# A change to a kernel

A Trainium2 kernel in raw Bass. Each change is traced through the code before it is run; then its result is given, and at the end why.

## The inputs

From the reference program:

~~~python
D_MODEL = 1024
BATCH = 1
SEQ = 256
DEPTH = 1
GRID_W = 64
CTX_LEN = 256
EPS = 1e-6
N_MOD = 6
D_HY = 512
HY_ORDER = 2
HY_BANDS = 16
HY_EMB = 1 + 2 * HY_BANDS
HY_FFN = 64
HY_DECAY_TARGET = 1e-2
HY_FAST_PCT = 0.3
HY_SLOW_PCT = 1.5
NA_HEADS = 8
HEAD_DIM = 64
D_NA = NA_HEADS * HEAD_DIM
WIN_ROWS = 8
WIN_COLS = 16
ROPE_THETA = 10000.0
NEG_INF = -1e30
PEER_HEADS = 8
PEER_N_KEYS = 128
PEER_N_EXPERTS = PEER_N_KEYS * PEER_N_KEYS
PEER_TOPK = 16
PEER_D_KEY = 256
PEER_D_HALF = PEER_D_KEY // 2
PEER_BLOCK = 128
COL_HY = 0
COL_Q = COL_HY + 3 * D_HY
COL_K = COL_Q + D_NA
COL_V = COL_K + D_NA
COL_G_HY = COL_V + D_NA
COL_G_NA = COL_G_HY + D_MODEL
N_PROJ = COL_G_NA + D_MODEL
DEPTH_2 = 2
N_HEADS = 8
HEAD_DIM_2 = 128
N_KV_HEADS = 2
Q_PER_KV = N_HEADS // N_KV_HEADS
ATTN_WIDTH = N_HEADS * HEAD_DIM_2
KV_WIDTH = N_KV_HEADS * HEAD_DIM_2
IDX_HEADS = 8
IDX_DIM = 64
TOPK_MAX = 256
Q_BLOCK = 128
ROPE_THETA_2 = 500000.0
ROPE_FRACTION = 4
SSD_EXPAND = 2
SSD_HEAD_DIM = 64
def setup_inputs(seed=0):
    out = dict(first_inputs(seed))
    for name, value in second_inputs(seed + 1).items():
        if name != "x":
            out[name + "_2"] = value
    return out
def setup_inputs(seed=0):
    import zlib
    import numpy as np
    out = dict(_drawn_inputs(seed))
    spreads = {}
    factors = {'q_norm_g': 5.428,
     'k_norm_g': 4.98,
     'na_rpb': 13.408,
     'ssd_conv_b_2': 4.934,
     'ssd_norm_w_2': 3.517,
     'ffn_conv_b_2': 5.364,
     'norm_final_w_2': 8.05,
     'hy_sin_freq': 3.373,
     'norm_ffn_w_2': 4.513}
    for name, (base, spread) in spreads.items():
        noise = np.random.default_rng([zlib.crc32(name.encode()), seed]).standard_normal(out[name].shape)
        drawn = base * np.exp(spread * noise) if base else spread * noise
        out[name] = jnp.asarray(drawn.astype(out[name].dtype))
    for name, factor in factors.items():
        out[name] = (out[name] * factor).astype(out[name].dtype)
    return out
~~~

## The kernel

This version passes the check below. Parts that the changes do not touch are left out, as marked.

~~~python
import math
from contextlib import ExitStack
import numpy as np
import concourse.bass as bass
from concourse import mybir
from concourse.alu_op_type import AluOpType as ALU
ACT = mybir.ActivationFunctionType
F32 = mybir.dt.float32
F32R = mybir.dt.float32r
I32 = mybir.dt.int32
U32 = mybir.dt.uint32
AX = mybir.AxisListType.X
P = 128
SEQ, D = 256, 1024
TT = SEQ // P
KD = D // P
# ... lines 17 to 19 left out
D_HY, NA_HEADS, HD = 512, 8, 64
HY_T = D_HY // P
BANDS, FFN_HY = 16, 64
GRID_W, WIN_COLS, WIN_ROWS = 64, 16, 8
# ... lines 24 to 29 left out
FFN = 2816
FT = FFN // P
CHUNK = 1024
RING = 6
SPLIT_RING = 4
GLU_RING = 8
# ... lines 36 to 40 left out
def chunked(w, nk, nn):
    K, N = w.shape
# ... lines 43 to 75 left out
def hyena_constants():
    L = SEQ
# ... lines 78 to 98 left out
    tt = np.linspace(0.0, 1.0, L, dtype=np.float32)[:, None]
# ... lines 100 to 114 left out
def lay_out(i):
# ... lines 116 to 154 left out
    col = np.arange(GRID_W)
    dr = r[None, :] - r[:, None] + WIN_ROWS - 1
    dc = np.clip(col[None, :] - col[:, None], -(WIN_COLS - 1), WIN_COLS - 1) + WIN_COLS - 1
    bias = i["na_rpb"][0][:, dr[:, None, :, None], dc[None, :, None, :]].reshape(NA_HEADS, TT, P, SEQ)
# ... lines 159 to 185 left out
    up = i["ffn_w_up_2"].reshape(LAYERS, D, 2, FT // 2, 2 * P).transpose(0, 1, 3, 2, 4).reshape(LAYERS, D, 2 * FFN)
# ... lines 187 to 191 left out
    bank, before, held, r = {}, {}, [0] * BANKS, 0
# ... lines 193 to 199 left out
        bank[(name, i)], before[(name, i)] = b, held[b]
        held[b] += 1
    return bank, before
def psum_order():
    g = []
    add = lambda name, n=1: g.extend((name, i) for i in range(n))
    def ada(ch):
        g.append(("ada", ch))
        if ch >= 1:
            g.append(("adaT", ch - 1))
    for i in range(3):
        ada(i), g.append(("mlp", i))
    ada(3), add("filter", 8), g.append(("adaT", 3)), add("absum", 2)
# ... lines 213 to 222 left out
    for h in range(NA_HEADS + 1):
        if h < NA_HEADS:
            g.extend([("nas", 2 * h), ("nas", 2 * h + 1)])
        if h >= 1:
# ... lines 227 to 234 stand in the diff
        add(L + "hT", KD), add(L + "qkv", 8), add(L + "small", 2), add(L + "xbc", 24)
        add(L + "qT", 10), add(L + "qiT", 5), add(L + "is", 6)
        g.extend([(L + "z", n) for n in range(4)])
        for t in range(TT):
            banks = range(2 * t, 4 * t + 2)
            g.extend([(L + "s", b) for b in banks] + [(L + "z", 4 + 2 * t), (L + "z", 5 + 2 * t)])
            if t == 0:
                g.append((L + "acs", 0))
# ... lines 243 to 252 left out
        i = SSD_G * TT
        g.extend([(L + "y", i - 1), (L + "yo", i - 1)])
        add(L + "pa", 4), add(L + "yT", 16), add(L + "ps", 4)
# ... lines 256 to 262 stand in the diff
        for j in range(n):
            a, b = groups(j)
            for k in range(k_parts):
                ends = k == k_parts - 1
                w.append((name, l, first + j * k_parts + k, width, turn[(out, b)] + 1 if ends else turn[(out, a)],
                          ends, split))
    def features(name, out, n, l=None):
        w.extend((name, l, j, CHUNK, turn[(out, j)] + 1, True, True) for j in range(n))
    two = lambda j: (2 * j, 2 * j + 1)
    rows("w_ada", "ada", ADA_FIRST, lambda j: (j, j), split=False)
    features("w_in_hy", "zhy", 12)
    rows("w_in", "zqkv", 3, lambda j: ((0, 1), (2, 5), (6, 9))[j])
    for h in range(1, NA_HEADS + 1):
        for k in range(2):
            kp, c = 2 * ((h - 1) % 2) + k, (h - 1) // 2
            done = turn[("nap", 2 * h - 2)] if kp < 2 else turn[("gate", 2 * c)] if kp == 2 else turn[("gate", 2 * c + 1)] + 1
            w.append(("w_in", None, 12 + 4 * c + kp, CHUNK, done, kp == 3, True))
        w.extend(("w_adaT", None, DOTS_PER_HEAD * (h - 1) + i, CHUNK, turn[("nao", h - 1)] + 1, True, False)
                 for i in range(DOTS_PER_HEAD))
# ... lines 282 to 288 stand in the diff
        rows("w2_small", L + "small", 1, two, 1, l=l, width=8 * 104)
        features("w2_xbc", L + "xbc", 24, l)
        rows("w2_z", L + "z", 4, two, l=l)
        rows("w2_g", L + "gate", 4, two, l=l)
        rows("w2_pa", L + "pa", 2, two, l=l)
        rows("w2_ps", L + "ps", 2, two, 8, l=l)
        rows("w2_o", L + "wo", 2, two, l=l)
        for c in range(FT // 2 + 1):
            if c < FT // 2:
                w.extend(("w2_up", l, 4 * c + m, CHUNK, turn[(L + "up", 4 * c + m)] + 1, True, True) for m in range(4))
            for k in range(2 * c - 2, 2 * c):
                if k >= 0:
                    last = k == FT - 1
                    done = ("dn", 3) if last else ("dn", 0) if c == FT // 2 else ("up", 4 * c + 3)
                    w.append(("w2_dn", l, k, CHUNK, turn[(L + done[0], done[1])] + (done != ("dn", 0)), last, True))
    return w
class Progress:
    def __init__(self, eng, steps):
        self.eng, self.steps, self.n, self.last = eng, steps, 0, None
    def done(self, ins):
        self.n += 1
        ins.then_inc(self.steps, 1)
        self.last = (self.steps, self.n)
    def reaches(self, ins, sem, value):
        ins.then_inc(sem, 1)
        self.last = (sem, value)
    def settle(self):
        self.eng.wait_ge(*self.last)
def build(nc, d, where, out):
    ctx = ExitStack()
    sb = lambda n, cols, rows=P, dt=F32: ctx.enter_context(nc.sbuf_tensor(n, [rows, cols], dt))
    order = psum_order()
    turn = {g: n for n, g in enumerate(order)}
    assert len(turn) == len(order)
    bank_of, before_of = psum_banks(order)
    wplan = weight_order(turn)
    split_chunks = [c for c, w in enumerate(wplan) if w[6]]
    split_turn = {c: n for n, c in enumerate(split_chunks)}
# ... lines 327 to 329 left out
    wring = ctx.enter_context(nc.sbuf_tensor("wring", [P, RING, CHUNK], F32))
    with nc.sbuf_tensor("pair_rows", [P, 4 * SPLIT_RING * CHUNK], F32) as pair_rows:
        pass
    w_hi = ctx.enter_context(nc.sbuf_tensor("w_hi", [P, SPLIT_RING, CHUNK], F32R))
    w_lo = ctx.enter_context(nc.sbuf_tensor("w_lo", [P, SPLIT_RING, CHUNK], F32R))
    a_hi = ctx.enter_context(nc.sbuf_tensor("a_hi", [P, 2 * KD, SEQ], F32R))
    a_lo = ctx.enter_context(nc.sbuf_tensor("a_lo", [P, 2 * KD, SEQ], F32R))
# ... lines 337 to 340 left out
    dve_junk = sb("dve_junk", D)
    small = sb("small_values", 1024)
    ARENA = 24520
    arena = sb("arena", ARENA)
# ... lines 345 to 348 left out
    def V(name, j=0, n=1):
        a, _ = where["cols"][name]
        return cols[:, a + j:a + j + n]
# ... lines 352 to 362 left out
    ident, upto, ones, zeros = K("ident"), K("upto"), K("ones"), K("causal")[:, 0:P]
# ... lines 364 to 380 left out
    ada_sum = sm(968, ADA_DOTS)
    ada_col = sm(28, 64)[:, 32:64]
    sems = {}
    def S(name):
        if name not in sems:
            sems[name] = ctx.enter_context(nc.semaphore(name))
        return sems[name]
    psum_filled = S("psum_filled")
    bank_read = [S(f"bank_read{b}") for b in range(BANKS)]
    weights_in = [S(f"weights_in{r}") for r in range(RING)]
    second_block = [w[0] for w in wplan].index("w2_qkv")
# ... lines 392 to 397 stand in the diff
            return S("ada_dots"), dot_turn[c] + 1
        return (psum_filled, wplan[c][4]) if wplan[c][5] else (weights_used, inner_turn[c] + 1)
    class SplitStream:
        def __init__(self, step):
            self.step, self.n = step, 0
        def before(self, n):
            while self.n < len(split_chunks):
                c = split_chunks[self.n]
                freed = [c - RING]
                if self.n >= SPLIT_RING:
                    freed.append(split_chunks[self.n - SPLIT_RING])
                if max(wplan[f][4] for f in freed) > n or (c >= second_block and n <= turn[("acc", 3)]):
                    break
                self.step(self.n, c)
                self.n += 1
    streams = {}
    def due(eng, name, i):
        if id(eng) in streams:
            streams[id(eng)].before(turn[(name, i)])
    def bank(name, i):
        return psum[:, bank_of[(name, i)], :]
    def wait_filled(eng, name, i):
        due(eng, name, i)
        eng.wait_ge(psum_filled, turn[(name, i)] + 1)
    def read_value(name, i):
        return bank_read[bank_of[(name, i)]], before_of[(name, i)] + 1
    def wait_read(eng, name, i):
        due(eng, name, i)
        eng.wait_ge(*read_value(name, i))
# ... lines 427 to 429 left out
    A_G = A_K + 5120
# ... lines 431 to 443 left out
    G = area(A_G, 2, D)
    A_F = A_R + hyw_n
    filt = area(A_F, 2, 4, 512)
    A_FT = A_F + 4096
# ... lines 448 to 452 left out
    xs = area(A_FT + 2048, TT, D)
# ... lines 454 to 468 left out
    HY_AT, NA_AT = KD, KD + HY_T
# ... lines 470 to 509 left out
    def pair(n):
        s_ = n % PAIRS
        if s_ < 4:
            return area(s_ * PAIR, PAIR)
        if s_ < 7:
            return wring_rows[:, (s_ - 4) * PAIR:(s_ - 3) * PAIR]
        if s_ < 8:
            return area(A_S + 6144, PAIR)
        return pair_rows[:, (s_ - 8) * PAIR:(s_ - 7) * PAIR]
# ... lines 519 to 539 left out
    AT_AT = KD
# ... lines 541 to 551 left out
    GLU_AT = KD
    conv_o = area(5632, 8, SEQ)
# ... lines 554 to 558 left out
    def index_heads(b_):
        if b_ < 2:
            return 0, P, list(range(b_, IDX_HEADS, 2))
        first = 4 * ((b_ - 2) // 2) + b_ % 2
        return 1, SEQ, [first, first + 2]
# ... lines 564 to 566 left out
    def row_b(name, a, n):
        return d[name][0:1, a:a + n].to_broadcast([P, n])
    block = ctx.enter_context(nc.Block())
    def finish(sp):
        sp.wait_ge(S("out_ready"), 2)
        sp.dma_start(out, x[:]).then_inc(S("out_stored"), 16)
        sp.wait_ge(S("out_stored"), 16)
    @block.sync
    def _(sp):
        sp.dma_start(consts[:], d["consts"]).then_inc(S("consts_in"), 16)
        sp.dma_start(x[:], d["x"].rearrange("p (a b) -> p a b", b=D)).then_inc(S("x_in"), 16)
        for c, (name, l, i, n, *_) in enumerate(wplan):
            if second_block <= c < second_block + RING:
# ... lines 580 to 586 stand in the diff
            sp.dma_start(wring[:, c % RING, 0:n], src).then_inc(weights_in[c % RING], 16)
        finish(sp)
    @block.tensor
    def _(pe):
        state = {"turn": 0, "chunk": 0}
        def open_(name, i, early=False):
            if not early:
                assert turn[(name, i)] == state["turn"], (name, i, order[state["turn"]])
                state["turn"] += 1
            if before_of[(name, i)]:
                pe.wait_ge(bank_read[bank_of[(name, i)]], before_of[(name, i)])
            return bank(name, i)
        def close(ins):
            ins.then_inc(psum_filled, 1)
        def take(name, l=None):
# ... lines 602 to 604 left out
            assert wplan[c][:2] == (name, l), (wplan[c], name, l)
            state["chunk"] += 1
            if c not in split_turn:
# ... lines 608 to 614 stand in the diff
            ins.then_inc(weights_used, 1)
        mm = lambda o, a, b, start, stop: nc.tensor.matmul(o, a, b, start=start, stop=stop, skip_group_check=True)
        def product(o, w_part, a_part, k0, nk, lhs_is_a, start, stop):
            for k in range(nk):
                pairs = ((w_hi, a_hi), (w_lo, a_hi), (w_hi, a_lo))
                if not lhs_is_a:
                    pairs = ((w_hi, a_hi), (w_hi, a_lo), (w_lo, a_hi))
                for p_, (wt, at_) in enumerate(pairs):
                    w_, a_ = w_part(wt, k), a_part(at_, k0 + k)
                    m = mm(o, a_ if lhs_is_a else w_, w_ if lhs_is_a else a_, start and k == 0 and p_ == 0,
                           stop and k == nk - 1 and p_ == 2)
            return m
        def rows_mm(o, a0, nk, t, w, n, start=True, stop=True, at=0):
            W = w[0].shape[-1] // nk
            part = lambda wt, k: w[wt is w_lo][:, k * W + at:k * W + at + n]
            return product(o, part, lambda at_, k: at_[:, k, t * P:(t + 1) * P], a0, nk, True, start, stop)
        def columns_of_rows(name, l, outs, srcs, k_parts=4, nk=2, before=None):
            o = [open_(*g) for g in outs]
# ... lines 633 to 642 left out
        def feature_mm(name, l, out_, i):
            w = take(name, l)
            o = open_(out_, i)
            part = lambda wt, k: w[wt is w_lo][:, k * P:(k + 1) * P]
# ... lines 647 to 718 left out
        for m_ in range(12):
# ... lines 720 to 765 left out
        def na_out(h):
# ... lines 767 to 776 left out
            close(m)
        gate_banks = []
        def half_gates(h):
            c, part = (h - 1) // 2, (h - 1) % 2
            if part == 0:
                gate_banks[:] = [open_("gate", 2 * c + t, early=True) for t in range(TT)]
            for kp in (2 * part, 2 * part + 1):
                w = take("w_in")
                for t in range(TT):
                    m = rows_mm(gate_banks[t], 2 * kp, 2, t, w, 512, kp == 0, kp == 3)
                    if kp == 3:
                        close(m)
                if kp < 3:
                    chunk_used(m)
            if part:
                state["turn"] += TT
        for h in range(NA_HEADS + 1):
            if h < NA_HEADS:
                na_scores(h)
# ... lines 796 to 801 stand in the diff
        for n, (name, at_) in enumerate((("w_hy_out", HY_AT), ("w_na_out", NA_AT))):
            for half in range(2):
                g = 4 * n + 2 * half
                columns_of_rows(name, None, [("mix", g), ("mix", g + 1)], [at_, at_], 2)
        pe.wait_ge(S("merged"), 1)
        for k in range(KD):
# ... lines 808 to 819 stand in the diff
        for k in range(KD):
            transposes("hfT", k, [xs[:, t, tile(k)] for t in range(TT)])
        for k in range(KD):
            wait_read(pe, "hfT", k)
        for t in range(TT):
            for half in range(2):
                transposes("hfrow", 2 * t + half, [modT[2][:, 4 * half + j, tile(t)] for j in range(4)])
        pe.wait_ge(S("modulated_lo"), 3 * KD)
        for m_ in range(16):
            feature_mm("w_pq", None, "pq", m_)
        pe.wait_ge(S("keys_in"), 16)
        for m_ in range(16):
            wait_read(pe, "pq", m_)
        for t in range(TT):
            for q_ in range(4):
                o = open_("ps", 4 * t + q_)
# ... lines 836 to 845 stand in the diff
                    n = TOPK * g + j
# ... lines 847 to 856 stand in the diff
            for k in range(KD):
                transposes(L + "hT", k, [xs[:, t, tile(k)] for t in range(TT)])
            for k in range(KD):
# ... lines 860 to 863 left out
            for t in range(TT):
                close(rows_mm(open_(L + "small", t)[:, 0:104], 0, KD, t, w, 104))
# ... lines 866 to 890 left out
            for t in range(TT):
# ... lines 892 to 907 left out
                for b_ in range(2 * t + 2):
                    kt, half = b_ // 2, b_ % 2
# ... lines 910 to 975 left out
                transposes(L + "mT", k, [merged2[:, t, tile(k)] for t in range(TT)])
            for k in range(KD):
                wait_read(pe, L + "mT", k)
# ... lines 979 to 986 left out
            for c in range(FT // 2 + 1):
# ... lines 988 to 990 left out
                for k in range(2 * c - 2, 2 * c) if c else ():
                    w = take("w2_dn", l)
                    pe.wait_ge(S("glu_ready"), FT * l + k + 1)
# ... lines 994 to 1002 left out
    def _(act):
        a = Progress(act, S("scalar_steps"))
        A = nc.scalar.activation
# ... lines 1006 to 1008 left out
        def weights_high(n, c):
            act.wait_ge(weights_in[c % RING], 16 * (c // RING + 1))
            if n >= SPLIT_RING:
                act.wait_ge(*used(split_chunks[n - SPLIT_RING]))
            if second_block <= c < second_block + SPLIT_RING:
                act.wait_ge(S("pair_used"), split_freed(n % SPLIT_RING * CHUNK))
            width = wplan[c][3]
            a.reaches(A(w_hi[:, n % SPLIT_RING, 0:width], wring[:, c % RING, 0:width], ACT.Copy), hi_ready, n + 1)
        streams[id(act)] = SplitStream(weights_high)
# ... lines 1018 to 1020 left out
        def read_out(name, i, out_, in_, func=ACT.Copy, **kw):
            wait_filled(act, name, i)
            a.reaches(A(out_, in_, func, **kw), *read_value(name, i))
# ... lines 1024 to 1029 left out
        def modulated_high(n):
            for k in range(KD):
                wait_read(act, ("hT0", "hcT", "hfT")[n], k)
                at_ = KD * (n % 2) + k
# ... lines 1034 to 1070 left out
        for m_ in range(12):
# ... lines 1072 to 1080 left out
        a.reaches(A(nstd, nsum, ACT.Sqrt, scale=1.0 / HD, bias=K("epscol")), S("na_std"), 1)
# ... lines 1082 to 1085 left out
        def na_turned(h):
# ... lines 1087 to 1091 left out
            s_ = slice(64 * (h % 2), 64 * (h % 2) + 64)
            read_high("nao", h, a_hi[s_, NA_AT + h // 2, :], bank("nao", h)[s_, 0:SEQ])
        for h in range(NA_HEADS + 1):
            if h < NA_HEADS:
                for t in range(TT):
                    due(act, "nas", 2 * h + t)
# ... lines 1098 to 1100 left out
                    read_out("nas", 2 * h + t, nap[h % 2][:, t, :], bank("nas", 2 * h + t), ACT.Exp,
                             bias=amax[:, 2 * h + t:2 * h + t + 1],
                             accum_out=asum[:, 2 * h + t:2 * h + t + 1])
            if h == 0:
                act.wait_ge(S("c_row_in"), 16)
                a.reaches(A(dve_junk[:], dve_junk[:], ACT.Silu), S("c_row_ready"), 1)
            if h >= 1:
                na_turned(h - 1)
        for n in range(8):
            wait_read(act, "gate", n)
# ... lines 1111 to 1118 stand in the diff
        modulated_high(2)
        for n in range(1, 4, 2):
            read_out("hfrow", n, xs[:, n // 2, 512 * (n % 2):512 * (n % 2) + 512], bank("hfrow", n))
        for m_ in range(1, 16, 2):
            read_out("pq", m_, pqT[:, m_, :], bank("pq", m_)[:, 0:SEQ])
        for t in range(TT):
            for q_ in range(4):
# ... lines 1126 to 1131 stand in the diff
        pick_exp(0)
        pick_exp(1)
        for q in range(PICKS // BATCH):
            cols_q = slice(BATCH * q % TOPK, BATCH * q % TOPK + BATCH)
            act.wait_ge(S("pair_dot"), BATCH * (q + 1))
            a.reaches(A(pact[:, cols_q], pdot[:, cols_q], ACT.Gelu), S("gelu_ready"), q + 1)
            act.wait_ge(S("pw_ready"), q + 1)
            for n in range(BATCH * q, BATCH * (q + 1)):
                if n >= 2 * BATCH:
                    act.wait_ge(S("pair_used"), n - 2 * BATCH + 1)
                a.reaches(A(diag[:, n % (2 * BATCH), :], ident, ACT.Copy, scale=pw[:, n % TOPK:n % TOPK + 1]),
# ... lines 1143 to 1145 left out
        def scaled_high(name, n, wcol):
            for k in range(n):
                read_high(name, k, a_hi[:, k, :], bank(name, k)[:, 0:SEQ], scale=V(wcol, k))
        for l in range(LAYERS):
# ... lines 1150 to 1180 left out
            for t in range(TT):
# ... lines 1182 to 1197 left out
                for b_ in range(2 * t + 2):
                    kt, half = b_ // 2, b_ % 2
# ... lines 1200 to 1212 left out
            for i in range(SSD_G * TT):
# ... lines 1214 to 1216 left out
                for half in range(2):
                    wait_filled(act, L + "seg", 2 * i + half)
                    for j in range(4):
                        h = g * HPG + 4 * half + j
                        o = Lm[:, i % 2, (4 * half + j) * P:(4 * half + j + 1) * P]
                        src, bias = bank(L + "seg", 2 * i + half)[:, j * P:(j + 1) * P], nacs_s[:, 32 * c + h:32 * c + h + 1]
                        if j < 3:
                            a.done(A(o, src, ACT.Exp, bias=bias))
                        else:
                            a.reaches(A(o, src, ACT.Exp, bias=bias), *read_value(L + "seg", 2 * i + half))
                for n in (i - 1, i) if c else ():
                    read_out(L + "gate", n, sig2[:, n % 2, 512 * (n // 2):512 * (n // 2) + 512], bank(L + "gate", n),
                             ACT.Sigmoid)
            due(act, L + "pa", 0)
            act.wait_ge(S("yz_ready"), l + 1)
            for t in range(TT):
                for g in range(SSD_G):
                    a.done(A(Lm[:, g // 2, g % 2 * 512:g % 2 * 512 + 512], X[:, t, 512 * g:512 * g + 512], ACT.Square,
                             accum_out=gsum[:, 4 * t + g:4 * t + g + 1]))
                a.settle()
            a.reaches(A(gstd, gsum, ACT.Sqrt, scale=1.0 / 512, bias=K("epscol")), S("gstd_ready"), l + 1)
            scaled_high(L + "yT", 16, f"snw{l}")
            for k in range(KD):
                read_high(L + "mT", k, a_hi[:, k, :], bank(L + "mT", k)[:, 0:SEQ])
            due(act, L + "wo", 3)
# ... lines 1242 to 1252 stand in the diff
    @block.vector
# ... lines 1254 to 1259 stand in the diff
            dve.wait_ge(S("std_ready"), n + 1)
            m = len(srcs)
            v.done(T.reciprocal(rinv[:, 0:m], std[:, 0:m]))
            v.settle()
            for i, (s_, o) in enumerate(zip(srcs, dsts)):
# ... lines 1265 to 1268 left out
        def modulated(n, name, s_, shifts):
            for k in range(KD):
                wait_filled(dve, name, k)
                readv(name, k, T.tensor_scalar(modT[n][:, k, :], bank(name, k)[:, 0:SEQ], mod_a[:, s_, k:k + 1],
                                               shifts[k], ALU.mult, ALU.add))
            for k in range(KD):
                dve.wait_ge(S("modulated_hi"), KD * n + k + 1)
                at_ = KD * (n % 2) + k
                v.reaches(T.tensor_tensor(a_lo[:, at_, :], modT[n][:, k, :], a_hi[:, at_, :].bitcast(F32),
                                          ALU.subtract), S("modulated_lo"), KD * n + k + 1)
        def read_low(name, i, hi, lo, in_, scale=None):
            wait_filled(dve, name, i)
            dve.wait_ge(S("read_high"), hi_turn[(name, i)] + 1)
            if scale is None:
                ins = T.tensor_tensor(lo, in_, hi.bitcast(F32), ALU.subtract)
            else:
                ins = T.scalar_tensor_tensor(out=lo, in0=in_, scalar=scale, in1=hi.bitcast(F32), op0=ALU.mult,
                                             op1=ALU.subtract)
            readv(name, i, ins)
        def tt(o, a_, b_, op):
            v.done(T.tensor_tensor(o, a_, b_, op))
# ... lines 1290 to 1324 left out
        for o_ in range(2):
            wait_filled(dve, "absum", o_)
            readv("absum", o_, T.reciprocal(rnorm[:, o_, :], bank("absum", o_)))
            for t in range(TT):
                fw, bw, tmp = filt[:, t, 2 * o_, :], filt[:, t, 2 * o_ + 1, :], dve_junk[:, t * 512:(t + 1) * 512]
# ... lines 1330 to 1338 left out
                ins = T.tensor_tensor(bw, bw, rnorm[:, o_, :], ALU.mult)
# ... lines 1340 to 1351 left out
        for m_ in range(12):
# ... lines 1353 to 1369 left out
        def gated_parts(at_, value, gate, sem, n):
            v.done(T.tensor_tensor(a_hi[:, at_, :], value, gate, ALU.mult))
            v.done(T.tensor_tensor(value, value, gate, ALU.mult))
            v.settle()
            v.reaches(T.tensor_tensor(a_lo[:, at_, :], value, a_hi[:, at_, :].bitcast(F32), ALU.subtract), sem, n)
# ... lines 1375 to 1440 left out
        for t in range(TT):
# ... lines 1442 to 1450 left out
            ins = T.tensor_tensor(nat[:, t, :], nat[:, t, :], dve_junk[:], ALU.add)
# ... lines 1452 to 1461 left out
        def na_low(h):
            s_, at_ = slice(64 * (h % 2), 64 * (h % 2) + 64), NA_AT + h // 2
            read_low("nao", h, a_hi[s_, at_, :], a_lo[s_, at_, :], bank("nao", h)[s_, 0:SEQ])
        def gate_bias(c):
            dve.wait_ge(S("bias_gate_in"), 32)
            for n in (2 * c, 2 * c + 1):
                wait_filled(dve, "gate", n)
                readv("gate", n, T.tensor_tensor(sig(n), bank("gate", n), bias_gate[c // 2][:, c % 2 * 512:c % 2 * 512 + 512],
                                                 ALU.add))
        ada_chunks = [c for c, w in enumerate(wplan) if w[0] == "w_adaT"]
        def ada_dots(n0, n1):
            dve.wait_ge(S("c_row_ready"), 1)
            for n in range(n0, n1):
                c = ada_chunks[n]
                w = wring[:, c % RING, :]
                dve.wait_ge(weights_in[c % RING], 16 * (c // RING + 1))
                v.reaches(T.tensor_tensor_reduce(out=w, in0=w, in1=dve_junk[:], scale=1.0, scalar=0.0, op0=ALU.mult,
                                                op1=ALU.add, accum_out=ada_sum[:, n:n + 1]), S("ada_dots"), n + 1)
        masked_bias(0)
        for h in range(NA_HEADS):
            if h + 1 < NA_HEADS:
                masked_bias(h + 1)
            for t in range(TT):
                i = 2 * h + t
                wait_filled(dve, "nas", i)
# ... lines 1487 to 1493 stand in the diff
                v.done(T.reciprocal(ainv[:, i:i + 1], asum[:, i:i + 1]))
                v.settle()
                v.reaches(T.tensor_scalar(nap[h % 2][:, t, :], nap[h % 2][:, t, :], ainv[:, i:i + 1], None, ALU.mult),
                         S("na_prob"), i + 1)
            if h:
# ... lines 1499 to 1510 stand in the diff
        dve.wait_ge(S("sig_ready"), 8)
        for n in range(8):
            src, half, t = n // 4, n // 2 % 2, n % 2
            sg = sig(2 * (2 * src + half) + t)
            mg = merged[:, t, 512 * half:512 * half + 512]
            wait_filled(dve, "mix", n)
            if src == 0:
                readv("mix", n, T.tensor_tensor(mg, bank("mix", n), sg, ALU.mult))
            else:
                readv("mix", n, T.tensor_tensor(sg, bank("mix", n), sg, ALU.mult))
                v.settle()
                ins = T.tensor_tensor(mg, mg, sg, ALU.add)
# ... lines 1523 to 1526 left out
        for k in range(KD):
            read_low("mT", k, a_hi[:, k, :], a_lo[:, k, :], bank("mT", k)[:, 0:SEQ])
        for n in range(4):
# ... lines 1530 to 1536 stand in the diff
            ins = T.tensor_tensor(xv, xv, tmp, ALU.add)
            if n == 3:
                v.reaches(ins, S("x_updated"), 1)
            else:
                v.done(ins)
        norm_scale(1, [x[:, 0, :], x[:, 1, :]], [xs[:, 0, :], xs[:, 1, :]])
        modulated(2, "hfT", 2, [ada_col[:, 8 + k:9 + k] for k in range(KD)])
        for n in range(0, 4, 2):
            wait_filled(dve, "hfrow", n)
            readv("hfrow", n, T.tensor_copy(xs[:, n // 2, 512 * (n % 2):512 * (n % 2) + 512], bank("hfrow", n)))
# ... lines 1547 to 1552 stand in the diff
            dve.wait_ge(*mark)
        def best_sixteen(n, vals, work, top, pos):
            for i in range(n):
                v.done(T.max(top[:, i, 0:8], vals[:, i, :]))
# ... lines 1557 to 1568 left out
        bc = lambda ap, ax, shape: ap.unsqueeze(ax).to_broadcast(shape)
        heads_n = TT * PEER_HEADS
        def pick(g):
            if g % PEER_HEADS == 0:
                for q_ in range(4):
                    wait_read(dve, "ps", 4 * (g // PEER_HEADS) + q_)
# ... lines 1575 to 1588 left out
            v.reaches(T.tensor_scalar(best, best, best_one, None, ALU.subtract), S("peer_shifted"), g + 1)
            yield from passed()
            grids = [oh[:, s_, :].rearrange("p (a b) -> p a b", b=16) for s_ in range(2)]
            for s_ in range(2):
                tt(grids[s_], bc(bpos[:, s_, :], 2, [P, 16, 16]), bc(K("count16"), 1, [P, 16, 16]), ALU.is_equal)
            yield from passed()
            for s_ in range(2):
                tt(grids[s_], grids[s_], bc(topi[:, s_, :], 1, [P, 16, 16]), ALU.mult)
# ... lines 1597 to 1602 left out
        def weigh(q):
            g, cols_q = BATCH * q // TOPK, slice(BATCH * q % TOPK, BATCH * q % TOPK + BATCH)
            dve.wait_ge(S("gelu_ready"), q + 1)
            v.reaches(T.tensor_tensor(pw[:, cols_q], pact[:, cols_q], pexp[:, g, cols_q], ALU.mult),
                     S("pw_ready"), q + 1)
# ... lines 1608 to 1613 stand in the diff
                                                           G[:, 1, hs], ALU.mult))
                v.settle()
                ins = T.tensor_tensor(x[:, t, hs], x[:, t, hs], dve_junk[:, hs], ALU.add)
                if t == TT - 1 and half:
# ... lines 1618 to 1621 left out
        for n in range(8):
            wait_filled(dve, "ps", n)
# ... lines 1624 to 1667 left out
        def conv_in(name, i, o, wcol, bcol, taps, stride, col):
            wait_filled(dve, name, i)
            ps = bank(name, i)[:, 0:SEQ]
            ts(o, ps, V(wcol, stride * (taps - 1) + col), V(bcol, col), ALU.mult, ALU.add)
            for j in range(1, taps):
                v.settle()
                ins = T.scalar_tensor_tensor(out=o[:, j:SEQ], in0=ps[:, 0:SEQ - j],
                                             scalar=V(wcol, stride * (taps - 1 - j) + col), in1=o[:, j:SEQ],
                                             op0=ALU.mult, op1=ALU.add)
                if j < taps - 1:
                    v.done(ins)
            readv(name, i, ins)
            v.settle()
        for l in range(LAYERS):
# ... lines 1682 to 1708 left out
            for t in range(TT):
# ... lines 1710 to 1716 left out
                for h in range(1, IDX_HEADS):
                    v.settle()
                    ins = T.scalar_tensor_tensor(out=sc, in0=rel[:, h, 0:n_keys], scalar=wi[:, h:h + 1], in1=sc,
# ... lines 1720 to 1760 left out
            def attended_low(t):
                for c in range(KVH):
                    at_ = slice(AT_AT + 4 * c, AT_AT + 4 * c + 4)
# ... lines 1764 to 1807 left out
            def ssd_y(i):
# ... lines 1809 to 1812 left out
                if c:
                    wait_filled(dve, L + "yo", i)
                    tmp = dve_junk[:, 0:512]
# ... lines 1816 to 1821 left out
            for i in range(SSD_G * TT):
                g, c = i // TT, i % TT
                for half in range(2):
                    wait_read(dve, L + "seg", 2 * i + half)
# ... lines 1826 to 1840 left out
            for t in range(TT):
                ins = T.tensor_tensor(X[:, t, :], X[:, t, :], zs[:, t, :], ALU.mult)
# ... lines 1843 to 1849 left out
            for t in range(TT):
                xg = X[:, t, :].rearrange("p (g e) -> p g e", e=512)
                ins = T.tensor_tensor(xg, xg, bc(ginv[:, 4 * t:4 * t + 4], 2, [P, 4, 512]), ALU.mult)
# ... lines 1853 to 1858 left out
            for n in range(8):
# ... lines 1860 to 1866 left out
                if src == 0:
                    readv(L + name, m_, T.tensor_tensor(mg, bank(L + name, m_), sg, ALU.mult))
                else:
                    readv(L + name, m_, T.tensor_tensor(sg, bank(L + name, m_), sg, ALU.mult))
                    v.settle()
                    ins = T.tensor_tensor(mg, mg, sg, ALU.add)
# ... lines 1873 to 1876 left out
            for k in range(KD):
                read_low(L + "mT", k, a_hi[:, k, :], a_lo[:, k, :], bank(L + "mT", k)[:, 0:SEQ])
            def residual(name, value):
                for i in range(4):
# ... lines 1881 to 1883 left out
                    readv(name, i, T.tensor_tensor(xv, xv, bank(name, i), ALU.add))
                v.settle()
                dve.sem_inc(S("x_updated"), 1)
# ... lines 1887 to 1904 stand in the diff
        dve.wait_ge(S("final_w_in"), 16)
        v.settle()
        for t in range(TT):
            v.reaches(T.scalar_tensor_tensor(out=x[:, t, :], in0=x[:, t, :], scalar=rinv[:, t:t + 1], in1=final_w,
                                            op0=ALU.mult, op1=ALU.mult), S("out_ready"), t + 1)
    @block.gpsimd
# ... lines 1911 to 1916 stand in the diff
                pool.wait_ge(S("pair_used"), split_freed((SPLIT_RING + r) * CHUNK))
            nc.gpsimd.tensor_tensor(w_lo[:, r, 0:width], wring[:, c % RING, 0:width],
                                    w_hi[:, r, 0:width].bitcast(F32), ALU.subtract).then_inc(lo_ready, 1)
        streams[id(pool)] = SplitStream(weights_low)
# ... lines 1921 to 1926 left out
        for h in range(NA_HEADS):
            if h == 1:
                pool.wait_ge(S("na_rows"), 1)
                pool.dma_start(dve_junk[:], row_b("c_row", 0, D)).then_inc(S("c_row_in"), 16)
# ... lines 1931 to 1933 left out
            if h == 1:
                for part in range(2):
                    pool.dma_start(bias_gate[part], row_b("b_in_row", 3 * D_HY + 1536 + part * D, D)
                                   ).then_inc(S("bias_gate_in"), 16)
        wait_filled(pool, "mT", KD - 1)
        pool.wait_ge(S("merged"), 1)
        wait_filled(pool, "gate", 7)
# ... lines 1941 to 1947 stand in the diff
                pool.wait_ge(S("picks_ready"), g + 1)
            if n >= PAIRS:
                pool.wait_ge(S("pair_used"), n - PAIRS + 1)
            pool.indirect_dma_start(out=pair(n), out_offset=None, in_=d["peer_uv"],
                                    in_offset=bass.IndirectOffsetOnAxis(ap=pidx[:, g, j:j + 1], axis=0)
                                    ).then_inc(S(f"pair_in{n % PAIRS}"), 16)
        wait_filled(pool, "acc", 3)
        due(pool, "L0.hT", 0)
# ... lines 1956 to 1958 left out
        wait_filled(pool, f"L{LAYERS - 1}.mT", KD - 1)
        pool.dma_start(final_w, row_b("final_w", 0, D)).then_inc(S("final_w_in"), 16)
        due(pool, f"L{LAYERS - 1}.dn", 3)
    ctx.close()
# ... lines 1963 to 1973 left out
~~~

## The check

Each version is built for the chip and then run in the instruction-level simulator with its race detector on. The run must end, and the outputs must be finite and agree with the reference within bounds. A version can fail by a data race, a semaphore race, a deadlock, NaN or inf, wrong values, a read of memory that it has not written, or a refusal by the build. The simulator fills memory that was never written with NaN and refuses most reads of bytes that still belong to an earlier tile.

## Change 1, to the kernel above

~~~diff
--- before.py
+++ after.py
@@ -227,8 +227,9 @@
             if h % 2 == 0:
                 g.extend([("gate", h - 2), ("gate", h - 1)])
             g.extend([("nap", 2 * h - 2), ("nap", 2 * h - 1), ("nao", h - 1)])
-    add("mix", 8), add("mT", KD), add("gb", 4), add("wout", 4)
+    add("mix", 8), add("mT", KD), add("gb", 2), add("wout", 4)
     add("hfT", KD), add("hfrow", 4), add("pq", 16), add("ps", 8)
+    add("gb2", 2)
     add("acc", 4)
     for l in range(LAYERS):
         L = f"L{l}."
@@ -256,7 +257,7 @@
         add(L + "mT", KD), add(L + "wo", 4)
         add(L + "fT", KD), add(L + "up", 2 * FT), add(L + "dn", 4)
     return g
-ADA_FIRST, ADA_DOTS, DOTS_PER_HEAD = 4, 32, 4
+ADA_FIRST, ADA_DOTS, DOTS_PER_HEAD, LATE_DOTS = 4, 32, 3, 8
 def weight_order(turn):
     w = []
     def rows(name, out, n, groups, k_parts=4, l=None, first=0, split=True, width=CHUNK):
@@ -282,7 +283,11 @@
     rows("w_hy_out", "mix", 2, two, 2)
     rows("w_na_out", "mix", 2, lambda j: (4 + 2 * j, 5 + 2 * j), 2)
     rows("w_out", "wout", 2, two)
-    features("w_pq", "pq", 16)
+    for m in range(16):
+        w.append(("w_pq", None, m, CHUNK, turn[("pq", m)] + 1, True, True))
+        if m % 2 == 0:
+            n = ADA_DOTS - LATE_DOTS + m // 2
+            w.append(("w_adaT", None, n, CHUNK, turn[("pq", m)] + 1, True, False))
     for l in range(LAYERS):
         L = f"L{l}."
         rows("w2_qkv", L + "qkv", 4, two, l=l)
@@ -392,6 +397,15 @@
     weights_used = S("weights_used")
     hi_ready = S("weights_hi_ready")
     lo_ready = S("weights_lo_ready")
+    lo_ready_v = S("weights_lo_ready_vector")
+    low_turn, low_counts = {}, {"pool": 0, "vector": 0}
+    for n_, c_ in enumerate(split_chunks):
+        who = "vector" if wplan[c_][0] in ("w2_up", "w2_dn") else "pool"
+        low_counts[who] += 1
+        low_turn[n_] = (who, low_counts[who])
+    def low_done(n):
+        who, count = low_turn[n]
+        return (lo_ready_v if who == "vector" else lo_ready), count
     dot_turn = {c: n for n, c in enumerate(c for c, w in enumerate(wplan) if w[0] == "w_adaT")}
     def used(c):
         if c in dot_turn:
@@ -580,7 +594,7 @@
                 sp.wait_ge(S("pair_used"), wring_freed(c % RING))
             if c >= RING:
                 if c - RING in split_turn:
-                    sp.wait_ge(lo_ready, split_turn[c - RING] + 1)
+                    sp.wait_ge(*low_done(split_turn[c - RING]))
                 else:
                     sp.wait_ge(*used(c - RING))
             src = d[name][i] if l is None else d[name][l, i]
@@ -608,7 +622,7 @@
                 pe.wait_ge(weights_in[c % RING], 16 * (c // RING + 1))
                 return wring[:, c % RING, :]
             n, width = split_turn[c], wplan[c][3]
-            pe.wait_ge(lo_ready, n + 1)
+            pe.wait_ge(*low_done(n))
             return w_hi[:, n % SPLIT_RING, 0:width], w_lo[:, n % SPLIT_RING, 0:width]
         def chunk_used(ins):
             assert not wplan[state["chunk"] - 1][5]
@@ -796,6 +810,14 @@
             if h >= 1:
                 half_gates(h)
                 na_out(h - 1)
+        def gate_rows(name, first, part):
+            pe.wait_ge(S("ada_cols"), part)
+            for n in range(2):
+                o = open_(name, n)
+                for j in range(4):
+                    col = ada_col[:, first + 4 * n + j:first + 4 * n + j + 1]
+                    m = mm(o[:, tile(j)], col.to_broadcast([P, P]), ident, j == 0, j == 3)
+                close(m)
         pe.wait_ge(S("yh_ready"), HY_T)
         wait_read(pe, "nao", NA_HEADS - 1)
         wait_read(pe, "nao", NA_HEADS - 2)
@@ -808,12 +830,7 @@
             transposes("mT", k, [merged[:, t, tile(k)] for t in range(TT)])
         for k in range(KD):
             wait_read(pe, "mT", k)
-        pe.wait_ge(S("ada_cols"), 1)
-        for n, col in enumerate((0, 4, 24, 28)):
-            o = open_("gb", n)
-            for j in range(4):
-                m = mm(o[:, tile(j)], ada_col[:, col + j:col + j + 1].to_broadcast([P, P]), ident, j == 0, j == 3)
-            close(m)
+        gate_rows("gb", 0, 1)
         for c in range(2):
             columns_of_rows("w_out", None, [("wout", 2 * c), ("wout", 2 * c + 1)], [0, 0])
         pe.wait_ge(S("scaled"), 2)
@@ -836,10 +853,9 @@
                 for j in range(4):
                     m = mm(o[:, tile(j)], pqT[:, 4 * q_ + j, tile(t)], keysT[:, 4 * q_ + j, :], j == 0, j == 3)
                 close(m)
+        gate_rows("gb2", 24, 2)
         for t in range(TT):
             acc = [open_("acc", 2 * t + half) for half in range(2)]
-            for half in range(2):
-                mm(acc[half], zeros, G[:, 1, 0:512], True, False)
             for h in range(PEER_HEADS):
                 g = t * PEER_HEADS + h
                 for j in range(TOPK):
@@ -847,10 +863,10 @@
                     pe.wait_ge(S("diag_ready"), n + 1)
                     for half in range(2):
                         m = mm(acc[half], diag[:, n % (2 * BATCH), :],
-                               pair(n)[:, D + half * 512:D + (half + 1) * 512], False, False)
+                               pair(n)[:, D + half * 512:D + (half + 1) * 512], h + j == 0, False)
                     m.then_inc(S("pair_used"), 1)
             for half in range(2):
-                close(mm(acc[half], zeros, G[:, 1, 0:512], False, True))
+                close(mm(acc[half][:, 0:8], zeros, ident[:, 0:8], False, True))
         for l in range(LAYERS):
             L = f"L{l}."
             pe.wait_ge(S("scaled"), 3 + 2 * l)
@@ -1111,8 +1127,8 @@
             a.reaches(A(sig(n), sig(n), ACT.Sigmoid), S("sig_ready"), n + 1)
         for k in range(KD):
             read_high("mT", k, a_hi[:, k, :], bank("mT", k)[:, 0:SEQ])
-        for n in range(4):
-            read_out("gb", n, G[:, n // 2, 512 * (n % 2):512 * (n % 2) + 512], bank("gb", n))
+        for n in range(2):
+            read_out("gb", n, G[:, 0, 512 * n:512 * n + 512], bank("gb", n))
         due(act, "wout", 3)
         act.wait_ge(S("x_updated"), 1)
         norm_std(1, [x[:, 0, :], x[:, 1, :]])
@@ -1126,6 +1142,8 @@
                 n = 16 * t + 4 * q_
                 read_out("ps", 4 * t + q_, scr[:, n:n + 4, :],
                          bank("ps", 4 * t + q_).rearrange("p (a b) -> p a b", b=P))
+        for n in range(2):
+            read_out("gb2", n, G[:, 1, 512 * n:512 * n + 512], bank("gb2", n))
         def pick_exp(g):
             act.wait_ge(S("peer_shifted"), g + 1)
             a.reaches(A(pexp[:, g, :], bests[:, g % 2, :], ACT.Exp, accum_out=psum_e[:, g:g + 1]), S("peer_exp"), g + 1)
@@ -1242,11 +1260,29 @@
             act.wait_ge(S("x_updated"), 3 + 2 * l)
             norm_std(3 + 2 * l, [x[:, 0, :], x[:, 1, :]])
             scaled_high(L + "fT", KD, f"ffnw{l}")
-            for i in range(FT):
-                due(act, L + "up", 4 * (i // 2) + i % 2)
-                act.wait_ge(S("gate_conv"), FT * l + i + 1)
-                o = conv_o[:, (i // 2) % 2 * 4 + i % 2, :]
-                a.reaches(A(o, o, ACT.Silu), S("gate_silu"), FT * l + i + 1)
+            def glu_high(c):
+                for m_ in range(2):
+                    i = 2 * c + m_
+                    act.wait_ge(S("glu_value"), FT * l + i + 1)
+                    a.reaches(A(a_hi[:, GLU_AT + i % GLU_RING, :], conv_o[:, c % 2 * 4 + 2 + m_, :], ACT.Copy),
+                              S("glu_high"), FT * l + i + 1)
+            for c in range(FT // 2):
+                for m_ in range(4):
+                    n, col = 4 * c + m_, 2 * c + m_ if m_ < 2 else FT + 2 * c + m_ - 2
+                    wait_filled(act, L + "up", n)
+                    if c >= 2:
+                        act.wait_ge(S("glu_ready"), FT * l + 2 * (c - 2) + 2)
+                    a.reaches(A(conv_o[:, c % 2 * 4 + m_, :], bank(L + "up", n)[:, 0:SEQ], ACT.Identity,
+                                bias=V(f"fcb{l}", col), scale=V(f"fcw{l}", 2 * 2 * FT + col)),
+                              S("first_tap"), 2 * FT * l + n + 1)
+                    if m_ == 0 and c:
+                        glu_high(c - 1)
+                    if m_ >= 2:
+                        i = 2 * c + m_ - 2
+                        act.wait_ge(S("gate_conv"), FT * l + i + 1)
+                        o = conv_o[:, c % 2 * 4 + m_ - 2, :]
+                        a.reaches(A(o, o, ACT.Silu), S("gate_silu"), FT * l + i + 1)
+            glu_high(FT // 2 - 1)
         due(act, BIG(LAYERS - 1) + "dn", 3)
         act.wait_ge(S("x_updated"), 6)
         norm_std(6, [x[:, 0, :], x[:, 1, :]])
@@ -1254,6 +1290,14 @@
     def _(dve):
         v = Progress(dve, S("vector_steps"))
         T = nc.vector
+        def weights_low(n, c):
+            if low_turn[n][0] != "vector":
+                return
+            dve.wait_ge(hi_ready, n + 1)
+            width, r = wplan[c][3], n % SPLIT_RING
+            v.reaches(T.tensor_tensor(w_lo[:, r, 0:width], wring[:, c % RING, 0:width], w_hi[:, r, 0:width].bitcast(F32),
+                                      ALU.subtract), *low_done(n))
+        streams[id(dve)] = SplitStream(weights_low)
         def readv(name, i, ins):
             v.reaches(ins, *read_value(name, i))
         def norm_scale(n, srcs, dsts):
@@ -1487,7 +1531,7 @@
                 v.reaches(T.tensor_reduce(amax[:, i:i + 1], bank("nas", i), AX, ALU.max, negate=True),
                          S("na_max"), i + 1)
             if h:
-                ada_dots(DOTS_PER_HEAD * (h - 1), DOTS_PER_HEAD * (h - 1) + 2)
+                ada_dots(DOTS_PER_HEAD * (h - 1), DOTS_PER_HEAD * h)
             for t in range(TT):
                 i = 2 * h + t
                 wait_read(dve, "nas", i)
@@ -1499,12 +1543,12 @@
                 if h % 2 == 0:
                     gate_bias(h // 2 - 1)
                 na_low(h - 1)
-                ada_dots(DOTS_PER_HEAD * (h - 1) + 2, DOTS_PER_HEAD * h)
         gate_bias(NA_HEADS // 2 - 1)
         na_low(NA_HEADS - 1)
-        ada_dots(ADA_DOTS - DOTS_PER_HEAD, ADA_DOTS)
+        early = ADA_DOTS - LATE_DOTS
+        ada_dots(early - DOTS_PER_HEAD, early)
         v.settle()
-        tt(ada_col, ada_sum, V("b_ada", 16, ADA_DOTS), ALU.add)
+        tt(ada_col[:, 0:early], ada_sum[:, 0:early], V("b_ada", 16, early), ALU.add)
         v.settle()
         v.reaches(T.scalar_tensor_tensor(out=mod_a[:, 2, :], in0=ada_col[:, 16:24], scalar=1.0, in1=V("g2n", 0, 8),
                                         op0=ALU.add, op1=ALU.mult), S("ada_cols"), 1)
@@ -1530,7 +1574,7 @@
             c, t = n // 2, n % 2
             wait_filled(dve, "wout", n)
             wait_read(dve, "gb", c)
-            tmp = dve_junk[:, 512 * (n % 2):512 * (n % 2) + 512]
+            tmp = xs[:, 0, 512 * (n % 2):512 * (n % 2) + 512]
             readv("wout", n, T.tensor_tensor(tmp, bank("wout", n), G[:, 0, 512 * c:512 * c + 512], ALU.mult))
             v.settle()
             xv = x[:, t, 512 * c:512 * c + 512]
@@ -1547,6 +1591,12 @@
         for m_ in range(0, 16, 2):
             wait_filled(dve, "pq", m_)
             readv("pq", m_, T.tensor_copy(pqT[:, m_, :], bank("pq", m_)[:, 0:SEQ]))
+            n = ADA_DOTS - LATE_DOTS + m_ // 2
+            ada_dots(n, n + 1)
+        v.settle()
+        late = slice(ADA_DOTS - LATE_DOTS, ADA_DOTS)
+        v.reaches(T.tensor_tensor(ada_col[:, late], ada_sum[:, late], V("b_ada", 40, LATE_DOTS), ALU.add),
+                  S("ada_cols"), 2)
         def passed():
             mark = v.last
             yield
@@ -1608,6 +1658,7 @@
         def peer_residual(t):
             for half in range(2):
                 wait_filled(dve, "acc", 2 * t + half)
+                wait_read(dve, "gb2", half)
                 v.settle()
                 hs = slice(512 * half, 512 * half + 512)
                 readv("acc", 2 * t + half, T.tensor_tensor(dve_junk[:, hs], bank("acc", 2 * t + half),
@@ -1887,18 +1938,39 @@
             residual(L + "wo", 3 + 2 * l)
             norm_scale(3 + 2 * l, [x[:, 0, :], x[:, 1, :]], [xs[:, 0, :], xs[:, 1, :]])
             scaled_low(L + "fT", range(KD), f"ffnw{l}")
+            def glu_parts(c):
+                for m_ in range(2):
+                    i = 2 * c + m_
+                    at_, value = GLU_AT + i % GLU_RING, conv_o[:, c % 2 * 4 + 2 + m_, :]
+                    dve.wait_ge(S("glu_high"), FT * l + i + 1)
+                    v.reaches(T.tensor_tensor(a_lo[:, at_, :], value, a_hi[:, at_, :].bitcast(F32), ALU.subtract),
+                              S("glu_ready"), FT * l + i + 1)
             for c in range(FT // 2):
                 for m_ in range(4):
-                    col = 2 * c + m_ if m_ < 2 else FT + 2 * c + m_ - 2
-                    o = conv_o[:, c % 2 * 4 + m_, :]
-                    conv_in(L + "up", 4 * c + m_, o, f"fcw{l}", f"fcb{l}", 3, 2 * FT, col)
+                    n, col = 4 * c + m_, 2 * c + m_ if m_ < 2 else FT + 2 * c + m_ - 2
+                    o, ps = conv_o[:, c % 2 * 4 + m_, :], bank(L + "up", n)[:, 0:SEQ]
+                    wait_filled(dve, L + "up", n)
+                    dve.wait_ge(S("first_tap"), 2 * FT * l + n + 1)
+                    for j in (1, 2):
+                        ins = T.scalar_tensor_tensor(out=o[:, j:SEQ], in0=ps[:, 0:SEQ - j],
+                                                     scalar=V(f"fcw{l}", 2 * FT * (2 - j) + col), in1=o[:, j:SEQ],
+                                                     op0=ALU.mult, op1=ALU.add)
+                        if j == 1:
+                            v.done(ins)
+                            v.settle()
+                    readv(L + "up", n, ins)
+                    v.settle()
                     if m_ < 2:
                         dve.sem_inc(S("gate_conv"), 1)
+                    if m_ == 0 and c:
+                        glu_parts(c - 1)
                 for m_ in range(2):
                     i = 2 * c + m_
+                    value = conv_o[:, c % 2 * 4 + 2 + m_, :]
                     dve.wait_ge(S("gate_silu"), FT * l + i + 1)
-                    gated_parts(GLU_AT + i % GLU_RING, conv_o[:, c % 2 * 4 + m_, :],
-                                conv_o[:, c % 2 * 4 + 2 + m_, :], S("glu_ready"), FT * l + i + 1)
+                    v.reaches(T.tensor_tensor(value, value, conv_o[:, c % 2 * 4 + m_, :], ALU.mult),
+                              S("glu_value"), FT * l + i + 1)
+            glu_parts(FT // 2 - 1)
             residual(L + "dn", 4 + 2 * l)
         dve.wait_ge(S("std_ready"), 7)
         v.done(T.reciprocal(rinv[:, 0:2], std[:, 0:2]))
@@ -1911,6 +1983,8 @@
     def _(pool):
         pool.dma_start(xc, d["ctx"].rearrange("p (a b) -> p a b", b=D)).then_inc(S("ctx_in"), 16)
         def weights_low(n, c):
+            if low_turn[n][0] != "pool":
+                return
             pool.wait_ge(hi_ready, n + 1)
             width, r = wplan[c][3], n % SPLIT_RING
             if second_block <= c < second_block + SPLIT_RING:
@@ -1941,7 +2015,7 @@
         pool.dma_start(keysT, d["keysT"].rearrange("p (a b) -> p a b", b=P)).then_inc(S("keys_in"), 16)
         wait_filled(pool, "pq", 15)
         last = [c for c, w in enumerate(wplan) if w[0] == "w_pq"][-1]
-        pool.wait_ge(lo_ready, split_turn[last] + 1)
+        pool.wait_ge(*low_done(split_turn[last]))
         for n in range(PICKS):
             g, j = n // TOPK, n % TOPK
             if j == 0:
~~~

### Trace

**1. The diff, hunk by hunk.**
- PSUM order: "gb" shrinks to 2, and "gb2" (2) goes between "ps" and "acc".
- DOTS_PER_HEAD goes 4 → 3; LATE_DOTS = 8. Eight w_adaT chunks are interleaved with w_pq.
- Low weight parts are split between `lo_ready` (Pool) and `lo_ready_v` (Vector, for w2_up and w2_dn). The sync, tensor and Pool waits go through `low_done`.
- `gate_rows` replaces the four-way gb loop. The acc group opens with its first pair product and closes with an 8-column zero product.
- ACT reads gb to G[:,0] and gb2 to G[:,1]. ACT takes the first conv tap and `glu_high`.
- Vector gets a SplitStream, regrouped dots, a wout tmp in xs, late dots, and the reworked GLU (`first_tap`, `glu_value`, `glu_high`).

**2. Dot counts.** Heads 1..8 give 8·3 = 24 = ADA_DOTS − LATE_DOTS. For m = 0,2,..,14, n = 24 + m/2 = 24..31. Vector runs dots 3(h−1)..3h at h = 1..7, then 21..24, then one per even pq. Bias columns are 16..39 early and 40..47 late. Early readers use ada_col 0:8 (gb), 8:16 (shifts) and 16:24 (mod_a); only gb2 uses 24:32, behind `pe.wait_ge(S("ada_cols"), 2)`. The late add follows `v.settle()`, whose last mark is ada_dots 32.

**3. Can the third dot, now before the softmax scaling, stall?** Each head has W W A A A. The third A reuses the slot of the second A of head h−1, read in Vector iteration h−1. The first A reuses the second W of h−1, whose high part is bounded by groups of earlier heads. No cycle there.

**4. The w_pq stretch.** The order is P0 A0 P1 P2 A1 P3 ..., period 3, so c−6 has the same kind: P4 reuses P0, and A2 reuses A0. The A0 dot is done after pq 0, before A2 is needed after pq 4. The loads before A_k need low parts of older P chunks from Pool, which emits them at `wait_filled(pool, "pq", 15)`. The skip of A chunks in `take` lies in left-out lines, but w_adaT was already interleaved with w_in there.

**5. Do the gathers overwrite a ring slot a dot still uses?** pair(4..6) lie in wring, and the dot also writes its slot. Pool waits for `picks_ready`; Vector's picks come after the settle on ada_dots 32. This order covers all eight late dots.

**6. Is dve_junk still silu(c) at the late dots?** The wout tmp was the printed writer in between, and it moved to xs[:,0]. modulated, hfrow and pq do not write dve_junk in their printed lines; norm_scale's and norm_std's bodies are partly left out. As for xs, its region is later written by norm_scale(1) and coexists with G and keysT. Merged data was consumed before mT filled. The tmp read precedes x_updated, which precedes norm_scale's writes.

**7. gb2 and acc.** Tensor opens ps, gb2, acc in the declared order, so the `turn` assert holds. G[:,1] is read only in peer_residual, behind `wait_read(dve, "gb2", half)`. For h+j == 0 the first pair product has start=True over all 512 columns, so the removed zero product is not needed. The close adds zeros to 8 columns. Columns 8..511 were last written by earlier matmuls, and the Trainium skill's PSUM page says matmuls complete in program order, so psum_filled covers them. The operands are [128,128] and [128,8] fp32, both legal.

**8. Low counts.** Pool and Vector each number their own chunks in issue order. Vector waits hi_ready n+1. ACT raised that after its waits on the raw load and on `used(split_chunks[n − 4])`, so w_lo's old readers are done. The ring reload waits `low_done`. Nothing else printed reads lo_ready by the old global index.

**9. Does the inserted `v.reaches` break a settle?** It replaces v.last with a later Vector instruction's mark. Queue order alone is no completion, but this is an actual completion wait on a later instruction of a strict FIFO engine, as mixed marks already were (readv after done).

**10. Can Vector block on a high part that ACT emits only after later Vector work?**
- At wo: u0..u2 have bound turn(wo 2). Vector emits them at due wo 2, ACT at `due(act, L + "wo", 3)`, before its x_updated wait. u3 needs fT 0, and ACT reaches that from the scaled transposes.
- At up 4c+1: ACT first needs glu_ready of c−2 and glu_value of c−1, both earlier on Vector. At up 4c+3 it needs gate_conv 2c+1, raised after m=0.
- At up 4c+4: u2', u3' need PE to have used dn 2c−2, 2c−1, which need glu_ready of c−1. Vector gave that after m=0 of c.
- At the end: dn 20 at up 43, dn 21 at dn 0. ACT finishes glu_high(10), whose glu_value precedes Vector's dn, then reaches a dn due point in the last layer. For layer 0 the next ACT due line is left out.

**11. GLU handshake.** c=0: first tap, gate_conv 1 and 2, silu, glu_value 1 and 2. c=1: up 4's tap, then glu_high(0), then Vector's glu_parts(0). c=2: ACT waits glu_ready 2 before rewriting the c=0 slots; that was raised at c=1, m=0. c=10: the final glu_high(10) and glu_parts(10) follow both loops. Indices are FT·l+i+1 for glu and 44·l+n+1 for first_tap, so layer 1 continues without a gap.

**12. PSUM collision between ACT's tap and Vector's taps?** Both read bank up n. Vector waits `S("first_tap")` for that n, so they are serial. The bank is released by Vector's last tap, after both. Weights use columns 88+col, 44+col and col, as conv_in did.

**13. New ACT writes.** conv_o was first written by Vector, so older users of that area matter. ACT waits up 0 filled, which needs fT's low parts from Vector, after Vector's earlier work. a_hi ring: i−8 was consumed by PE in iteration c−3, before up 4c filled. ACT Identity with per-partition scale and bias is an ordinary activation form.

**14. Weighing.** No printed line yields a certain fault. The riskiest new access is Vector's low split inside the up loop, closed by ACT emitting the same chunk at the same due point before any wait on later Vector work. The second is the late dots on dve_junk, closed by the tmp move, with some lines unseen. The forecast is a pass.

Verdict before the run: it passes the check (chance of passing: 80 in 100).

### Result

The version passed the check. It also gave the right result on a Trainium2 chip.

## Why change 1 passed

A near version failed with a data race:

~~~text
RaceCondition: Single-core race (core 0)
WRITE(arena) without proper synchronization with prior op READ(arena) which is PE instruction #1745, but this WRITE is only synchronized with PE instructions through #1739.
Prior Instruction I-3138 :  PE Matmult out=[dt.float32@psum_set+1024:[[4096, 128], [1, 512]]] in=[dt.float32@arena_set+9987:[[24520, 128], [1, 512]], dt.float32@consts_set+512:[[1233, 128], [1, 128]]] start_tensor_calc=True stop_tensor_calc=False tile_size=(128, 128) tile_position=(0, 0) 
[cut]
~~~

From that version to this one:

~~~diff
--- before.py
+++ after.py
@@ -857,6 +857,4 @@
         for t in range(TT):
             acc = [open_("acc", 2 * t + half) for half in range(2)]
-            for half in range(2):
-                mm(acc[half], zeros, G[:, 1, 0:512], True, False)
             for h in range(PEER_HEADS):
                 g = t * PEER_HEADS + h
@@ -866,8 +864,8 @@
                     for half in range(2):
                         m = mm(acc[half], diag[:, n % (2 * BATCH), :],
-                               pair(n)[:, D + half * 512:D + (half + 1) * 512], False, False)
+                               pair(n)[:, D + half * 512:D + (half + 1) * 512], h + j == 0, False)
                     m.then_inc(S("pair_used"), 1)
             for half in range(2):
-                close(mm(acc[half], zeros, G[:, 1, 0:512], False, True))
+                close(mm(acc[half][:, 0:8], zeros, ident[:, 0:8], False, True))
         for l in range(LAYERS):
             L = f"L{l}."
~~~

The easiest place to break was the opening of the accumulation. Change 1 makes `G[:, 1, ...]` late: ACT now fills it with `read_out("gb2", n, G[:, 1, 512 * n:512 * n + 512], ...)`, while Tensor runs on from `gate_rows("gb2", 24, 2)` into the acc groups. The near version opened them with `mm(acc[half], zeros, G[:, 1, 0:512], True, False)`. Multiplying by zeros still reads the operand, and no printed wait orders that read against ACT's write.

The message names such a product: `start_tensor_calc=True`, `stop_tensor_calc=False`, 512 columns from arena 9987. The write knew only PE #1739, the read is #1745. The writer is likely the gb2 0 copy: if #1739 closes gb2 0, four gb2 1 products and two openers end at #1745.

Here the first pair product starts the group with `h + j == 0`, and the closing product reads `ident[:, 0:8]`. Tensor no longer reads G. The remaining reader waits with `wait_read(dve, "gb2", half)`. The PSUM page's `first_mm` rule keeps the sum sound: the first product overwrites all 512 columns.

In the kernel before change 1 the same zero products were safe because ACT copied all four gb groups before `norm_std(1, ...)`, and Tensor later waited on `S("scaled"), 2`.

The trace in hindsight. The forecast was right. Step 7 decided it, but only in part: it checked that the sum stays right without the zero opener and that peer_residual waits for gb2. It did not ask whether the old openers' reads of G[:,1] would race with the late copy, which is the risk the near run shows. Step 14 named other places as riskiest. 

Steps 6, 10 and 13 rest partly on left-out lines: bodies of the norm helpers, the next ACT due line, older users of the conv_o area. The simulator pass and the correct chip result settle these doubts for the runs made. No chip run of the near version is shown.

To carry over. When a change makes a buffer's write later, list every instruction that reads it, including products with zeros whose value does not matter, and find the wait that orders each read with the new write.
